# A change to a kernel

A Trainium2 kernel in Tile. Each change is traced through the code before it is run; then its result is given, and at the end why.

## The inputs

From the reference program:

~~~python
D_MODEL = 1024
BATCH = 1
SEQ = 2048
DEPTH = 2
N_MEM = 256
BLOCK_Q = 128
MIX_WIDTH = D_MODEL
MEM_WIDTH = D_MODEL // 4
MAIN_WIDTH = MIX_WIDTH - MEM_WIDTH
MEM_HEADS = 4
MEM_DIM = MEM_WIDTH // MEM_HEADS
MLA_V = 64
MLA_HEADS = MAIN_WIDTH // MLA_V
MLA_NOPE = 64
MLA_ROPE = 32
MLA_QK = MLA_NOPE + MLA_ROPE
Q_LORA = 384
KV_LORA = 256
ROPE_THETA = 10000.0
MAX_POS_OFFSET = 4096
FOX_DIM = 64
FOX_HEADS = MAIN_WIDTH // FOX_DIM
EPS = 1e-6
N_A = (DEPTH + 1) // 2
N_B = DEPTH // 2
A_IN = Q_LORA + KV_LORA + MLA_ROPE + MEM_WIDTH + MIX_WIDTH
B_IN = 3 * MAIN_WIDTH + FOX_HEADS + MEM_WIDTH + MIX_WIDTH
kernel_name = "hybrid_mla_fox_memory_trunk"
_drawn_inputs = setup_inputs
def setup_inputs(seed: int = 0) -> dict:
    key = jax.random.key(seed)
    ks = jax.random.split(key, 16)
    f32 = jnp.float32
    def nrm(k, shape, fan_in):
        return jax.random.normal(k, shape, f32) * (fan_in ** -0.5)
    def gain(k, shape):
        return 1.0 + 0.01 * jax.random.normal(k, shape, f32)
    x = jax.random.normal(ks[0], (BATCH, SEQ, D_MODEL), f32)
    mem = jax.random.normal(ks[1], (BATCH, N_MEM, D_MODEL), f32)
    positions = (jax.random.randint(ks[2], (BATCH, 1), 0, MAX_POS_OFFSET, dtype=jnp.int32)
                 + jnp.arange(SEQ, dtype=jnp.int32)[None, :])
    return {
        "x": x,
        "mem": mem,
        "positions": positions,
        "norm_pre": gain(ks[3], (DEPTH, D_MODEL)),
        "norm_post": gain(ks[4], (DEPTH, D_MODEL)),
        "mem_norm": gain(ks[5], (D_MODEL,)),
        "w_mem_kv": nrm(ks[6], (DEPTH, D_MODEL, 2 * MEM_WIDTH), D_MODEL),
        "w_out": nrm(ks[7], (DEPTH, MIX_WIDTH, D_MODEL), MIX_WIDTH),
        "w_in_a": nrm(ks[8], (N_A, D_MODEL, A_IN), D_MODEL),
        "q_norm_a": gain(ks[9], (N_A, Q_LORA)),
        "kv_norm_a": gain(ks[10], (N_A, KV_LORA)),
        "w_q_up_a": nrm(ks[11], (N_A, Q_LORA, MLA_HEADS * MLA_QK), Q_LORA),
        "w_kv_up_a": nrm(ks[12], (N_A, KV_LORA, MLA_HEADS * (MLA_NOPE + MLA_V)), KV_LORA),
        "w_in_b": nrm(ks[13], (N_B, D_MODEL, B_IN), D_MODEL),
        "b_f": jax.random.uniform(ks[14], (N_B, FOX_HEADS), f32, 1.0, 4.0),
    }
def setup_inputs(seed=0):
    import zlib
    import numpy as np
    out = dict(_drawn_inputs(seed))
    spreads = {}
    factors = {'norm_pre': 3.072,
     'norm_post': 5.169,
     'mem_norm': 6.571,
     'q_norm_a': 7.62,
     'kv_norm_a': 4.515}
    for name, (base, spread) in spreads.items():
        noise = np.random.default_rng([zlib.crc32(name.encode()), seed]).standard_normal(out[name].shape)
        drawn = base * np.exp(spread * noise) if base else spread * noise
        out[name] = __import__('jax').numpy.asarray(drawn.astype(out[name].dtype))
    for name, factor in factors.items():
        out[name] = (out[name] * factor).astype(out[name].dtype)
    return out
~~~

## The kernel

This version passes the check below. Parts that the changes do not touch are left out, as marked.

~~~python
import math
from contextlib import ExitStack
import numpy as np
import concourse.bass as bass
import concourse.bass_isa as bass_isa
import concourse.tile as tile
from concourse import mybir
from concourse._compat import with_exitstack
F32 = mybir.dt.float32
F32R = mybir.dt.float32r
F16 = mybir.dt.float16
BF16 = mybir.dt.bfloat16
I32 = mybir.dt.int32
AF = mybir.ActivationFunctionType
ALU = mybir.AluOpType
AX = mybir.AxisListType
PSUM = bass.MemoryType.PSUM
DRAM = bass.MemoryType.DRAM
P = 128
D = 1024
S = 2048
NT = S // P
KC = D // P
G = 512
NG = S // G
HEADS = 12
DH = 64
NOPE = 64
ROPE = 32
QK = NOPE + ROPE
QL = 384
KVL = 256
NMEM = 256
MEMW = 256
# ... lines 35 to 40 stand in the diff
B_Q, B_K, B_V, B_F, B_QM, B_GATE = 0, 768, 1536, 2304, 2316, 2572
class Trunk:
    def __init__(self, tc, ins, out):
        self.tc, self.nc, self.i, self.out = tc, tc.nc, ins, out
        self.alt = 0
    def hi(self, eng, out, in_, scale=1.0):
        nc = self.nc
        if eng == "act":
            nc.scalar.activation(out, in_, AF.Copy, scale=scale)
        elif eng == "dve":
            if isinstance(scale, float) and scale == 1.0:
                nc.vector.tensor_copy(out, in_)
            else:
                nc.vector.tensor_scalar(out, in_, scale, None, op0=ALU.mult)
        else:
            nc.gpsimd.tensor_scalar(out, in_, scale, 0.0, op0=ALU.mult, op1=ALU.add)
    def lo(self, eng, out, in_, hi, scale=1.0):
        nc = self.nc
        e = nc.vector if eng == "dve" else nc.gpsimd
        if hi.dtype == F32R:
            hi = hi.bitcast(F32)
        if isinstance(scale, float) and scale == 1.0:
            e.tensor_tensor(out=out, in0=in_, in1=hi, op=ALU.subtract)
        else:
            e.scalar_tensor_tensor(out=out, in0=in_, scalar=scale, in1=hi, op0=ALU.mult, op1=ALU.subtract)
    def evac(self, out, in_):
        self.alt ^= 1
        if self.alt:
            self.nc.scalar.activation(out, in_, AF.Copy)
        else:
            self.nc.vector.tensor_copy(out, in_)
    def rstd(self, pool, ssq, n, width, bufs=None):
        nc = self.nc
        v = pool.tile([P, width], F32, name="rs_v", tag="rs_v", bufs=bufs)
        s = pool.tile([P, width], F32, name="rs_s", tag="rs_s", bufs=bufs)
        r = pool.tile([P, width], F32, name="rs_r", tag="rs_r", bufs=bufs)
        t = pool.tile([P, width], F32, name="rs_t", tag="rs_t", bufs=bufs)
        o = pool.tile([P, width], F32, name="rs_o", tag="rs_o", bufs=bufs)
        nc.vector.tensor_scalar(v, ssq, 1.0 / n, EPS, op0=ALU.mult, op1=ALU.add)
        nc.scalar.activation(s, v, AF.Sqrt)
        nc.vector.reciprocal(r, s)
        nc.vector.tensor_tensor(out=t, in0=r, in1=r, op=ALU.mult)
        nc.vector.tensor_tensor(out=t, in0=t, in1=v, op=ALU.mult)
        nc.vector.tensor_scalar(t, t, -0.5, 1.5, op0=ALU.mult, op1=ALU.add)
        nc.vector.tensor_tensor(out=o, in0=r, in1=t, op=ALU.mult)
        return o
    def mm3(self, out, pairs, start=True, stop=True):
        nc = self.nc
        n = len(pairs)
        for i, (a, b) in enumerate(pairs):
            nc.tensor.matmul(out, lhsT=a, rhs=b, start=start and i == 0, stop=stop and i == n - 1)
    def constants(self, ctx):
        tc, nc, i = self.tc, self.nc, self.i
        cp = ctx.enter_context(tc.tile_pool(name="consts", bufs=1))
        self.cp = cp
        idf = cp.tile([P, P], F32, name="idf")
        nc.gpsimd.memset(idf, 0.0)
        nc.gpsimd.affine_select(out=idf, in_=idf, compare_op=ALU.not_equal, fill=1.0, base=0,
                                pattern=[[-1, P]], channel_multiplier=1)
        idr = cp.tile([P, P], F32R, name="idr")
        nc.vector.tensor_copy(idr, idf)
        idb = cp.tile([P, P], BF16, name="idb")
        nc.vector.tensor_copy(idb, idf)
        mqk = cp.tile([P, P], BF16, name="mqk")
        nc.gpsimd.memset(mqk, 0.0)
        nc.gpsimd.affine_select(out=mqk, in_=mqk, compare_op=ALU.is_ge, fill=NEG, base=0,
                                pattern=[[-1, P]], channel_multiplier=1)
        mkq = cp.tile([P, P], BF16, name="mkq")
        nc.gpsimd.memset(mkq, 0.0)
        nc.gpsimd.affine_select(out=mkq, in_=mkq, compare_op=ALU.is_ge, fill=NEG, base=0,
                                pattern=[[1, P]], channel_multiplier=-1)
        ones = cp.tile([P, P], F32, name="ones")
        nc.gpsimd.memset(ones, 1.0)
        self.idf, self.idr, self.idb, self.mqk, self.mkq, self.ones = idf, idr, idb, mqk, mkq, ones
        dp = ctx.enter_context(tc.tile_pool(name="scratch", bufs=1, space=DRAM))
        self.dp = dp
        self.qs = [dp.tile([P, S], F32, name=f"qs{c}") for c in range(6)]
        self.ks = [dp.tile([P, S], F32, name=f"ks{c}") for c in range(6)]
# ... lines 119 to 125 left out
        self.fr = dp.tile([HEADS, 1 + 2 * NG, S], F32R, name="frd")
        self.vs = [dp.tile([S, HEADS * DH], F32, name=f"vs{l}") for l in range(2)]
        self.qms = [[dp.tile([P, S], F32, name=f"qms{l}_{c}") for c in range(2)] for l in range(2)]
        self.gs = [[dp.tile([P, S], F32, name=f"gs{l}_{c}") for c in range(KC)] for l in range(2)]
        self.kms = [[dp.tile([P, NMEM], F32, name=f"kms{l}_{c}") for c in range(2)] for l in range(2)]
# ... lines 131 to 134 left out
    def norm_t(self, pools, src, gain, hi_out, lo_out, sizes=D):
        nc = self.nc
        xp, sp, pp = pools
# ... lines 138 to 145 left out
        for half in range(2):
            pt = pp.tile([P, 4, P], F32, name="npt", tag="npt")
            for j in range(4):
                c = half * 4 + j
                nc.tensor.transpose(pt[:, j, :], xn[:, c * P:(c + 1) * P], self.idf)
            h = hi_out[:, half * 4:half * 4 + 4, :]
            self.hi("act", h, pt)
            self.lo("dve", lo_out[:, half * 4:half * 4 + 4, :], pt, h)
    def mem_kv(self):
        tc, nc, i = self.tc, self.nc, self.i
        with tc.tile_pool(name="mk", bufs=1) as mp, tc.tile_pool(name="mkx", bufs=2) as xp, \
             tc.tile_pool(name="mks", bufs=2) as sp, \
             tc.tile_pool(name="mkp", bufs=2, space=PSUM) as pp, \
             tc.tile_pool(name="mkp2", bufs=2, space=PSUM) as p2:
# ... lines 160 to 166 left out
            for l in range(2):
# ... lines 168 to 171 left out
                for c in range(KC):
                    self.hi("pool", wh[:, c, :], w[:, c, :])
                    self.lo("dve", wl[:, c, :], w[:, c, :], wh[:, c, :])
# ... lines 175 to 192 left out
    def rope_tables(self, tp, pp):
# ... lines 194 to 206 left out
        two_pi = 2.0 * math.pi
        parts, rest = [], two_pi
        for bits in (5, 13, 21):
            c = math.floor(rest * 2.0 ** bits) / 2.0 ** bits
            parts.append(c)
            rest -= c
        parts.append(float(np.float32(rest)))
        magic = 1.5 * 2.0 ** 23
        pi = float(np.nextafter(np.float32(math.pi), np.float32(0.0)))
        for g in range(NG):
# ... lines 217 to 222 left out
            for which, dst in (("cos", self.cos), ("sin", self.sin)):
# ... lines 224 to 232 left out
                if which == "cos":
                    nc.vector.tensor_scalar(r, r, math.pi / 2, None, op0=ALU.add)
# ... lines 235 to 238 left out
                else:
                    nc.scalar.activation(o, r, AF.Sin, scale=col[:, 1:2])
                nc.sync.dma_start(out=dst[:, sl], in_=o)
    def chunk_w(self, wp, wsrc, cols, eng_lo="pool"):
        nc = self.nc
        n = sum(b - a for a, b in cols)
        w = wp.tile([P, KC, P], F32, name="cw", tag="cw")
        off = 0
        for a, b in cols:
            nc.sync.dma_start(out=w[:, :, off:off + b - a], in_=wsrc[:, a:b].rearrange("(c p) n -> p c n", p=P))
            off += b - a
# ... lines 250 to 252 left out
        self.lo(eng_lo, wl[:, :, 0:n], w[:, :, 0:n], wh[:, :, 0:n])
        return wh, wl, n
    def proj_chunk(self, wp, stp, pp, wsrc, cols, hn, sink):
        wh, wl, n = self.chunk_w(wp, wsrc, cols)
        st = stp.tile([P, S], F32, name="pst", tag="pst")
        for g in range(NG):
# ... lines 259 to 271 left out
    def prologue(self, hp, src, l):
        tc, nc, i = self.tc, self.nc, self.i
        hn = []
        for g in range(NG):
            hh = hp.tile([P, KC, G], F32R, name=f"hh{g}")
            hl = hp.tile([P, KC, G], F32R, name=f"hl{g}")
            hn.append((hh, hl))
        with tc.tile_pool(name="prx", bufs=2) as xp, tc.tile_pool(name="prs", bufs=3) as sp, \
             tc.tile_pool(name="prp", bufs=3, space=PSUM) as pp, tc.tile_pool(name="prg", bufs=1) as gp:
# ... lines 281 to 287 left out
    def proj_a(self):
        tc, nc, i = self.tc, self.nc, self.i
        w = i["w_in_a"][0]
        with tc.tile_pool(name="hn", bufs=1) as hp:
            hn = self.prologue(hp, lambda t: i["x"][0, t * P:(t + 1) * P, :], 0)
            with tc.tile_pool(name="pw", bufs=2) as wp, tc.tile_pool(name="pst", bufs=2) as stp, \
                 tc.tile_pool(name="rt", bufs=1) as tp, \
                 tc.tile_pool(name="pp", bufs=6, space=PSUM) as pp:
# ... lines 296 to 318 left out
    def up_a(self):
        tc, nc, i = self.tc, self.nc, self.i
        with tc.tile_pool(name="uw", bufs=1) as up, tc.tile_pool(name="uwr", bufs=2) as rp, \
             tc.tile_pool(name="uc", bufs=2) as cpool, tc.tile_pool(name="us", bufs=2) as sp, \
             tc.tile_pool(name="ust", bufs=3) as stp, \
             tc.tile_pool(name="upp", bufs=5, space=PSUM) as pp, tc.tile_pool(name="ups", bufs=1, space=PSUM) as pss, \
             tc.tile_pool(name="upv", bufs=2, space=PSUM) as pv:
# ... lines 326 to 332 left out
            W = {}
            for nm, n, kc in (("qn", 768, 3), ("qr", 384, 3), ("qs", 384, 3), ("kn", 768, 2), ("kv", 768, 2)):
                W[nm] = [(up.tile([P, n], F32R, name=f"w{nm}h{c}"), up.tile([P, n], F32R, name=f"w{nm}l{c}"))
                         for c in range(kc)]
            hr = ROPE // 2
            for c in range(3):
                w = rp.tile([P, HEADS, QK], F32, name="uwq", tag="uw")
                nc.sync.dma_start(out=w.rearrange("p h d -> p (h d)"), in_=i["w_q_up_a"][0, c * P:(c + 1) * P, :])
                for nm, segs, d in (("qn", ((0, NOPE, 0),), NOPE), ("qr", ((NOPE, ROPE, 0),), ROPE),
                                    ("qs", ((NOPE + hr, hr, 0), (NOPE, hr, hr)), ROPE)):
                    h, lo = (x.rearrange("p (h d) -> p h d", d=d) for x in W[nm][c])
                    for a, n, o in segs:
                        self.hi("act", h[:, :, o:o + n], w[:, :, a:a + n])
                        self.lo("dve" if nm != "qs" else "pool", lo[:, :, o:o + n], w[:, :, a:a + n], h[:, :, o:o + n])
            for c in range(2):
                w = rp.tile([P, HEADS, NOPE + DH], F32, name="uwk", tag="uw")
                nc.sync.dma_start(out=w.rearrange("p h d -> p (h d)"), in_=i["w_kv_up_a"][0, c * P:(c + 1) * P, :])
                for nm, a in (("kn", 0), ("kv", NOPE)):
                    h, lo = (x.rearrange("p (h d) -> p h d", d=DH) for x in W[nm][c])
                    self.hi("pool", h, w[:, :, a:a + DH])
                    self.lo("dve", lo, w[:, :, a:a + DH], h)
            for g in range(NG):
# ... lines 355 to 360 left out
                for c in range(5):
                    self.hi("act", ch[:, c, :], c32[:, c, :], scale=gq[:, c:c + 1])
                    self.lo("dve", cl[:, c, :], c32[:, c, :], ch[:, c, :], scale=gq[:, c:c + 1])
                rs = []
                for nm, lo_c, hi_c, n in (("q", 0, 3, QL), ("k", 3, 5, KVL)):
                    acc = sp.tile([P, G], F32, name="uacc" + nm, tag="uacc" + nm, bufs=1)
                    nc.gpsimd.tensor_tensor(out=acc, in0=c32[:, lo_c, :], in1=c32[:, lo_c, :], op=ALU.mult)
                    for c in range(lo_c + 1, hi_c):
                        t = sp.tile([P, G], F32, name="usq", tag="usq")
                        nc.gpsimd.tensor_tensor(out=t, in0=c32[:, c, :], in1=c32[:, c, :], op=ALU.mult)
                        nc.gpsimd.tensor_tensor(out=acc, in0=acc, in1=t, op=ALU.add)
                    ps = pss.tile([P, G], F32, name="uss", tag="uss")
                    nc.tensor.matmul(ps, lhsT=self.ones, rhs=acc, start=True, stop=True)
                    v = self.rstd(sp, ps, n, G, bufs=1)
                    r = sp.tile([P, G], F32, name="ur" + nm, tag="ur" + nm)
                    nc.gpsimd.tensor_scalar(r, v, 1.0, 0.0, op0=ALU.mult, op1=ALU.add)
                    rs.append(r)
# ... lines 378 to 382 left out
                def up_mm(nm, m, lo_c):
                    ps = pp.tile([P, G], F32, name="upp", tag="upp")
                    prs = []
                    for c in range(len(W[nm])):
                        h, lo = W[nm][c]
                        ms = slice(m * P, (m + 1) * P)
                        prs += [(h[:, ms], ch[:, lo_c + c, :]), (h[:, ms], cl[:, lo_c + c, :]), (lo[:, ms], ch[:, lo_c + c, :])]
# ... lines 390 to 396 left out
                for m in range(3):
                    pr = up_mm("qr", m, 0)
# ... lines 399 to 411 left out
                for t in range(4):
# ... lines 413 to 418 left out
                    for n in range(2):
# ... lines 420 to 422 left out
                        for c in range(2):
                            h, lo = W["kv"][c]
                            prs += [(ch[:, 3 + c, tsl], h[:, ns]), (ch[:, 3 + c, tsl], lo[:, ns]), (cl[:, 3 + c, tsl], h[:, ns])]
                        self.mm3(ps, prs)
                        nc.scalar.activation(st[:, ns], ps, AF.Copy, scale=rt)
                    nc.sync.dma_start(out=self.vs[0][g * G + t * P:g * G + (t + 1) * P, :], in_=st)
    def proj_b(self):
# ... lines 430 to 432 left out
        with tc.tile_pool(name="hn", bufs=1) as hp, tc.tile_pool(name="fl", bufs=1) as fp:
            hn = self.prologue(hp, lambda t: self.h1[t], 1)
            fl = fp.tile([P, NT, HEADS], F32, name="flog")
            with tc.tile_pool(name="vw", bufs=2) as wp, tc.tile_pool(name="vst", bufs=3) as stp, \
                 tc.tile_pool(name="vpp", bufs=6, space=PSUM) as pp:
                for ch in range(3):
# ... lines 439 to 443 left out
                    for c in range(KC):
                        self.hi("pool", wh[:, c], wr[:, c])
                        self.lo("pool" if ch else "dve", wl[:, c], wr[:, c], wh[:, c])
                    for t in range(NT):
                        hh, hl = hn[t // 4]
                        o = slice((t % 4) * P, (t % 4) * P + P)
                        ps = pp.tile([P, VW], F32, name="vps", tag="vps")
                        self.mm3(ps, [pr for c in range(KC) for pr in (
                            (hh[:, c, o], wh[:, c]), (hh[:, c, o], wl[:, c]), (hl[:, c, o], wh[:, c]))])
                        nv = min(VW, HEADS * DH - ch * VW)
                        st = stp.tile([P, VW], F32, name="vst", tag="vst")
                        self.evac(st[:, 0:nv], ps[:, 0:nv])
                        nc.sync.dma_start(out=self.vs[1][t * P:(t + 1) * P, ch * VW:ch * VW + nv], in_=st[:, 0:nv])
                        if nv < VW:
                            nc.vector.tensor_copy(fl[:, t, :], ps[:, nv:VW])
            with tc.tile_pool(name="pw", bufs=2) as wp, tc.tile_pool(name="pst", bufs=2) as stp, \
                 tc.tile_pool(name="ft", bufs=1) as tp, tc.tile_pool(name="pp", bufs=5, space=PSUM) as pp, \
                 tc.tile_pool(name="fpp", bufs=2, space=PSUM) as fpp:
                for c in range(6):
                    self.proj_plain(wp, stp, pp, w, B_K + c * P, self.kbs[c], hn)
                    if c == 0:
                        self.forget(tp, fpp, fl)
                for c in range(6):
                    self.proj_plain(wp, stp, pp, w, B_Q + c * P, self.qbs[c], hn)
                for c in range(2):
                    self.proj_plain(wp, stp, pp, w, B_QM + c * P, self.qms[1][c], hn)
                for c in range(KC):
                    self.proj_gate(wp, stp, pp, w, B_GATE + c * P, self.gs[1][c], hn)
    def forget(self, tp, fpp, fl):
        nc, i = self.nc, self.i
        bf = tp.tile([P, HEADS], F32, name="fbf")
        self.bcast_row(bf, i["b_f"][0])
        nf = NT * HEADS
        z = tp.tile([P, NT, HEADS], F32, name="fz")
        nc.vector.tensor_tensor(out=z, in0=fl, in1=bf[:, None, :].to_broadcast([P, NT, HEADS]), op=ALU.add)
        a = tp.tile([P, NT, HEADS], F32, name="fa")
        nc.vector.tensor_scalar(a, z, -1.0, None, op0=ALU.mult)
        nc.vector.tensor_tensor(out=a, in0=a, in1=z, op=ALU.min)
        e = tp.tile([P, NT, HEADS], F32, name="fe")
        nc.scalar.activation(e, a, AF.Exp)
        nc.scalar.activation(e, e, AF.Ln, bias=1.0)
        nc.vector.tensor_scalar(z, z, 0.0, None, op0=ALU.min)
        lf = tp.tile([P, NT, HEADS], F32, name="flf")
        nc.vector.tensor_tensor(out=lf, in0=z, in1=e, op=ALU.subtract)
        cum = tp.tile([P, NT, HEADS], F32, name="fcum")
        nc.vector.memset(cum[:, 0, :], 0.0)
        for t in range(1, NT):
            nc.vector.tensor_tensor(out=cum[:, t, :], in0=cum[:, t - 1, :], in1=lf[:, t - 1, :], op=ALU.add)
        tri = tp.tile([P, P], F32, name="ftri")
        nc.gpsimd.memset(tri, 1.0)
        nc.gpsimd.affine_select(out=tri, in_=tri, compare_op=ALU.is_ge, fill=0.0, base=0,
                                pattern=[[1, P]], channel_multiplier=-1)
        F = tp.tile([HEADS, S], F32, name="fF")
        for g in range(NG):
            ps = fpp.tile([HEADS, G], F32, name="fps", tag="fps")
            for j in range(4):
                t = g * 4 + j
                o = ps[:, j * P:(j + 1) * P]
                nc.tensor.matmul(o, lhsT=lf[:, t, :], rhs=tri, start=True, stop=False)
                nc.tensor.matmul(o, lhsT=cum[:, t, :], rhs=self.ones, start=False, stop=True)
            nc.vector.tensor_copy(F[:, g * G:(g + 1) * G], ps)
        one = tp.tile([HEADS, G], F32R, name="fone")
        nc.vector.tensor_copy(one, self.ones[0:HEADS, 0:1].to_broadcast([HEADS, G]))
        for b in range(NG):
            sl = slice(b * G, (b + 1) * G)
            nc.gpsimd.dma_start(out=self.fr[:, 0, sl], in_=one)
            for g in range(NG):
                d = tp.tile([HEADS, G], F32, name="fd", tag="fd")
                nc.vector.tensor_scalar(d, F[:, sl], F[:, g * G:g * G + 1], -math.sqrt(DH), op0=ALU.subtract, op1=ALU.mult)
                dh = tp.tile([HEADS, G], F32R, name="fdh", tag="fdh", bufs=2)
                nc.vector.tensor_copy(dh, d)
                dl = tp.tile([HEADS, G], F32R, name="fdl", tag="fdl", bufs=2)
                self.lo("dve", dl, d, dh)
                nc.gpsimd.dma_start(out=self.fr[:, 1 + 2 * g, sl], in_=dh)
                nc.gpsimd.dma_start(out=self.fr[:, 2 + 2 * g, sl], in_=dl)
    def attention(self, l, y):
        tc, nc = self.tc, self.nc
        with ExitStack() as ctx:
            e = ctx.enter_context
            pools = dict(
                kr=e(tc.tile_pool(name="a_kr", bufs=1)), k=e(tc.tile_pool(name="a_k", bufs=2)),
# ... lines 525 to 552 stand in the diff
                for g in range(NG):
                    units.append(("mla" if l == 0 else "fox", h, g, st))
            for h in range(MEMH):
                st = {}
# ... lines 557 to 582 stand in the diff
        self.nk = {"mla": 4 * (g + 1), "fox": 4 * (g + 1), "mem": NMEM // P}[kind]
        self.scale = QK ** -0.5 if kind == "mla" else DH ** -0.5
        self.causal = kind != "mem"
    def load(self):
        K, nc, l, h, g, st = self.K, self.K.nc, self.l, self.h, self.g, self.st
        ap = K.ap
        sl = slice(g * G, (g + 1) * G)
        r = slice((h % 2) * DH, (h % 2) * DH + DH)
        if not st:
            self.load_head()
        if self.kind == "mla":
# ... lines 594 to 601 stand in the diff
            self.nmrow = qh[QK:QK + 1]
            self.passes = [((kh, QK + 1), (qh, QK + 1)), ((kl, QK), (qh, QK)), ((kh, QK), (ql, QK))]
            self.mx_ops = ((qh, QK), (kh, QK))
        else:
            src = K.qbs[h // 2] if self.kind == "fox" else K.qms[l][h // 2]
# ... lines 607 to 622 stand in the diff
            self.nmrow = qb[DH:DH + 1]
            self.passes = [((ka, P), (qa, P)), ((kb, nb), (qb, nb))]
    def load_head(self):
        K, nc, l, h, st = self.K, self.K.nc, self.l, self.h, self.st
        ap = K.ap
        r = slice((h % 2) * DH, (h % 2) * DH + DH)
        n = self.nk_all()
        if self.kind == "mla":
            kr = ap["kr"].tile([QK, S], F32, name="kraw", tag="kraw")
            nc.sync.dma_start(out=kr[0:NOPE], in_=K.ks[h // 2][r, :])
            nc.sync.dma_start(out=kr[NOPE:QK], in_=K.krs)
            kh = ap["k"].tile([QK + 1, S], F32R, name="kh", tag="kh")
            kl = ap["k"].tile([QK, S], F32R, name="kl", tag="kl")
            nc.vector.tensor_copy(kh[QK:QK + 1], K.ones[0:1, 0:1].to_broadcast([1, S]))
            for b in range(NG):
                sl = slice(b * G, (b + 1) * G)
                K.hi("pool", kh[0:QK, sl], kr[:, sl])
                K.lo("pool", kl[:, sl], kr[:, sl], kh[0:QK, sl])
            st["k"] = (kh, kl)
            vsrc = K.vs[l]
        else:
            w = n * P
            src = K.kbs[h // 2] if self.kind == "fox" else K.kms[l][h // 2]
            nb = DH + 1 + (2 * NG if self.kind == "fox" else 0)
            kr = ap["kr"].tile([P, w], F32, name="kraw", tag="kraw")
            nc.sync.dma_start(out=kr[0:DH], in_=src[r, :])
            nc.sync.dma_start(out=kr[DH:P], in_=src[r, :])
            ka = ap["k"].tile([P, w], F32R, name="kh", tag="kh")
            kb = ap["k"].tile([nb, w], F32R, name="kl", tag="kl")
            if self.kind == "fox":
                nc.gpsimd.dma_start(out=kb[DH:nb], in_=K.fr[h])
            else:
                nc.vector.tensor_copy(kb[DH:DH + 1], K.ones[0:1, 0:1].to_broadcast([1, w]))
            for b in range(max(1, w // G)):
                sl = slice(b * G, min((b + 1) * G, w))
                K.hi("pool", ka[:, sl], kr[:, sl])
                K.hi("dve", kb[0:DH, sl], kr[0:DH, sl])
                K.lo("pool", ka[DH:P, sl], kr[DH:P, sl], ka[DH:P, sl])
            st["k"] = (ka, kb)
            vsrc = K.vs[l] if self.kind == "fox" else K.vms[l]
        v = ap["v"].tile([P, n, DH], F32, name="vraw", tag="vraw")
        nc.sync.dma_start(out=v, in_=vsrc[:, h * DH:(h + 1) * DH].rearrange("(t p) d -> p t d", p=P))
        m = ap["s"].tile([P, 1], F32, name="vm", tag="vm")
        nc.vector.tensor_reduce(out=m, in_=v.rearrange("p t d -> p (t d)"), axis=AX.X, op=ALU.max, apply_absolute_value=True)
        ma = ap["s"].tile([P, 1], F32, name="vma", tag="vma")
        nc.gpsimd.partition_all_reduce(ma, m, channels=P, reduce_op=bass_isa.ReduceOp.max)
        nc.vector.tensor_scalar(ma, ma, 1.0e-30, None, op0=ALU.max)
        e = ap["s"].tile([P, 1], F32, name="ve", tag="ve")
        nc.vector.tensor_scalar(e.bitcast(I32), ma.bitcast(I32), 0x7F800000, None, op0=ALU.bitwise_and)
        sc = ap["s"].tile([P, 1], F32, name="vsc", tag="vsc")
        nc.vector.reciprocal(sc, e)
        nc.vector.tensor_scalar(sc, sc, 2.0 ** 14, None, op0=ALU.mult)
        iv = ap["s"].tile([P, 1], F32, name="viv", tag="viv")
        nc.vector.tensor_scalar(iv, e, 2.0 ** -14, None, op0=ALU.mult)
        vh = ap["v"].tile([P, n, DH + 2], F16, name="vh", tag="vh")
        vl = ap["v"].tile([P, n, DH], F16, name="vl", tag="vl")
        nc.gpsimd.memset(vh[:, :, DH:DH + 2], 1.0)
        K.hi("pool", vh[:, :, 0:DH], v, scale=sc)
        K.lo("dve", vl, v, vh[:, :, 0:DH], scale=sc)
        st["v"] = (vh, vl, iv)
    def nk_all(self):
        return NT if self.causal else NMEM // P
# ... lines 685 to 734 stand in the diff
                steps.append([(j, 0, 0, G, False), (j + 1, G, 0, G, False)])
            d = 4 * g
            steps.append([(d, 0, 0, G, True), (d + 1, G, P, G - P, True), (d + 3, 2 * G - P, 3 * P, P, True)])
            steps.append([(d + 2, 0, 2 * P, 2 * P, True)])
        else:
            steps.append([(0, 0, 0, G, False), (1, G, 0, G, False)])
# ... lines 741 to 778 stand in the diff
        vh, vl, _ = self.st["v"]
        if self.pv is None:
            self.pv = K.ap["pv"].tile([P, 4, DH + 1], F32, name="pv", tag="pv")
        for kt, off, q0, w, diag in blocks:
            for t in range(q0 // P, 4):
                o = off + t * P - q0
                for i, (p, v, n) in enumerate(((ph, vh, DH + 1), (ph, vl, DH), (pl, vh, DH + 1))):
                    nc.tensor.matmul(self.pv[:, t, 0:n], lhsT=p[:, o:o + P], rhs=v[:, kt, 0:n],
                                     start=self.first, stop=False, skip_group_check=True)
                    self.first = False
    def finish(self):
        K, nc, g, h = self.K, self.K.nc, self.g, self.h
        ap = K.ap
        iv = self.st["v"][2]
        r = ap["s"].tile([P, 4], F32, name="r4", tag="r4")
        nc.vector.reciprocal(r, self.pv[:, :, DH])
        col = (h if self.causal else HEADS + h) * DH
        nc.vector.scalar_tensor_tensor(out=self.y[:, 4 * g:4 * g + 4, col:col + DH], in0=self.pv[:, :, 0:DH], scalar=iv,
                                       in1=r[:, :, None].to_broadcast([P, 4, DH]), op0=ALU.mult, op1=ALU.mult)
def out_proj(K, l, y, resid, dst):
    tc, nc, i = K.tc, K.nc, K.i
    with tc.tile_pool(name="ow", bufs=1) as wp, tc.tile_pool(name="owr", bufs=2) as rp, \
         tc.tile_pool(name="ox", bufs=2) as xp, tc.tile_pool(name="os", bufs=3) as sp, \
         tc.tile_pool(name="opt", bufs=4, space=PSUM) as pt_, tc.tile_pool(name="opo", bufs=2, space=PSUM) as po:
        gain = wp.tile([P, D], F32, name="ogain")
        K.bcast_row(gain, i["norm_post"][l])
        W = []
        for c in range(KC):
            w = rp.tile([P, D], F32, name="ow", tag="ow")
            nc.sync.dma_start(out=w, in_=i["w_out"][l, c * P:(c + 1) * P, :])
            wh = wp.tile([P, D], F32R, name=f"owh{c}")
            wl = wp.tile([P, D], F32R, name=f"owl{c}")
            K.hi("act" if c % 2 else "dve", wh, w)
            K.lo("pool" if c % 2 else "dve", wl, w, wh)
            W.append((wh, wl))
        for t in range(NT):
            if t % 2 == 0:
                gt = xp.tile([P, KC, 2 * P], F32, name="ogt", tag="ogt")
                for c in range(KC):
                    nc.sync.dma_start(out=gt[:, c, :], in_=K.gs[l][c][:, t * P:(t + 2) * P])
            h = xp.tile([P, D], F32, name="oh", tag="oh")
            nc.sync.dma_start(out=h, in_=resid(t))
            zh = xp.tile([P, KC, P], F32R, name="ozh", tag="ozh")
            zl = xp.tile([P, KC, P], F32R, name="ozl", tag="ozl")
            for half in range(2):
                hs = slice(half * 4, half * 4 + 4)
                pt = pt_.tile([P, 4, P], F32, name="opt", tag="opt")
                for j in range(4):
                    c = half * 4 + j
                    nc.tensor.transpose(pt[:, j, :], y[:, t, c * P:(c + 1) * P], K.idf)
                z = xp.tile([P, 4, P], F32, name="oz", tag="oz")
                nc.vector.tensor_tensor(out=z, in0=pt, in1=gt[:, hs, (t % 2) * P:(t % 2) * P + P], op=ALU.mult)
                K.hi("act", zh[:, hs, :], z)
                K.lo("pool", zl[:, hs, :], z, zh[:, hs, :])
            ps = po.tile([P, D], F32, name="ops", tag="ops")
            for n in range(2):
                ns = slice(n * G, (n + 1) * G)
                K.mm3(ps[:, ns], [pr for c in range(KC) for pr in (
                    (zh[:, c, :], W[c][0][:, ns]), (zh[:, c, :], W[c][1][:, ns]), (zl[:, c, :], W[c][0][:, ns]))])
            sq = xp.tile([P, D], F32, name="osq", tag="osq", bufs=1)
            ssq = sp.tile([P, 1], F32, name="ossq", tag="ossq")
            nc.scalar.activation(sq, ps, AF.Square, accum_out=ssq)
            r = K.rstd(sp, ssq, D, 1)
            o = xp.tile([P, D], F32, name="oo", tag="oo")
            nc.vector.scalar_tensor_tensor(out=o, in0=ps, scalar=r, in1=gain, op0=ALU.mult, op1=ALU.mult)
            nc.vector.tensor_tensor(out=o, in0=o, in1=h, op=ALU.add)
            nc.sync.dma_start(out=dst(t), in_=o)
@with_exitstack
def trunk_kernel(ctx, tc, ins, out):
    K = Trunk(tc, ins, out)
    K.constants(ctx)
    K.mem_kv()
    K.proj_a()
    K.up_a()
    with tc.tile_pool(name="ya", bufs=1) as yp:
        y = yp.tile([P, NT, D], F32, name="ya")
        K.attention(0, y)
        out_proj(K, 0, y, lambda t: ins["x"][0, t * P:(t + 1) * P, :], lambda t: K.h1[t])
    K.proj_b()
    with tc.tile_pool(name="yb", bufs=1) as yp:
# ... lines 859 to 877 left out
~~~

## The check

Each version is built for the chip and then run in the instruction-level simulator with its race detector on. The run must end, and the outputs must be finite and agree with the reference within bounds. A version can fail by a data race, a semaphore race, a deadlock, NaN or inf, wrong values, a read of memory that it has not written, or a refusal by the build. The simulator fills memory that was never written with NaN and refuses most reads of bytes that still belong to an earlier tile. Tile gives a tile its slot at its first write; tiles of one tag take their slots in the order in which the code first writes them, while other ready work may be reordered; a deadlock over slots is found when the kernel is built. The race detector takes semaphore waits and drains, with what follows from them, as order. Queue order serves between TensorE's matmuls and transposes, except in the row-tile case below; on another engine it does not order a compute instruction's write after an earlier compute instruction's read, whatever the distance. It also counts as data races, when nothing orders them, two engines on one PSUM bank and 32-partition quadrant, reads included; two matmuls from different row tiles of one tiling mode into one bank and quadrant; and two Pool instructions in which different Q7 cores both read or both write the same 16 partitions, the cores being counted from each operand's start partition. A wait on an engine's compute instruction covers its earlier compute instructions. Most reads of SBUF or PSUM bytes last written under another tensor's name are refused, padding included.

## Change 1, to the kernel above

~~~diff
--- before.py
+++ after.py
@@ -35,6 +35,8 @@
 MEMH = 4
 EPS = 1e-6
 THETA = 10000.0
+LEAD = 3.0
+LAG = 2
 LOGP = 8.0 * math.log(2.0)
 NEG = -1.0e30
 A_CQ, A_CKV, A_KR, A_QM, A_GATE = 0, 384, 640, 672, 928
@@ -525,28 +527,31 @@
                 q=e(tc.tile_pool(name="a_q", bufs=2)), v=e(tc.tile_pool(name="a_v", bufs=2)),
                 p=e(tc.tile_pool(name="a_p", bufs=3)), s=e(tc.tile_pool(name="a_s", bufs=3)),
                 c=e(tc.tile_pool(name="a_c", bufs=1)),
-                ps=e(tc.tile_pool(name="a_ps", bufs=2, space=PSUM)),
+                ps=e(tc.tile_pool(name="a_ps", bufs=4, space=PSUM)),
                 pm=e(tc.tile_pool(name="a_pm", bufs=2, space=PSUM)),
                 pv=e(tc.tile_pool(name="a_pv", bufs=2, space=PSUM)),
             )
             self.ap = pools
             if l == 1:
                 self.qm_t, self.qb_t = [], []
-                ind = pools["c"].tile([1 + 2 * NG, NG, G], F32, name="ind")
-                nc.gpsimd.memset(ind, 1.0)
+                inds = []
                 for g in range(NG):
+                    ind = pools["q"].tile([1 + 2 * NG, G], F32, name="ind", tag="qh", bufs=5)
+                    nc.gpsimd.memset(ind, 1.0)
                     for lo_b, hi_b in ((-(1 + 2 * g), 0), (0, 2 + 2 * g)):
                         cm = 1 if lo_b else -1
                         base = lo_b if lo_b else hi_b
-                        nc.gpsimd.affine_select(out=ind[:, g, :], in_=ind[:, g, :], compare_op=ALU.is_ge, fill=0.0,
+                        nc.gpsimd.affine_select(out=ind, in_=ind, compare_op=ALU.is_ge, fill=0.0,
                                                 base=base, pattern=[[0, G]], channel_multiplier=cm)
+                    inds.append(ind)
+                for g in range(2 * NG):
+                    qb = pools["c"].tile([DH + 1 + 2 * NG, G], F32R, name=f"qb{g}")
+                    nc.vector.tensor_copy(qb[DH:DH + 1 + 2 * NG, :], inds[g % NG])
+                    self.qb_t.append(qb)
                 for g in range(NG):
                     qm = pools["c"].tile([DH + 1 + 2 * NG, G], F32R, name=f"qm{g}")
-                    qb = pools["c"].tile([DH + 1 + 2 * NG, G], F32R, name=f"qb{g}")
-                    for t in (qm, qb):
-                        nc.vector.tensor_copy(t[DH:DH + 1 + 2 * NG, :], ind[:, g, :])
+                    nc.vector.tensor_copy(qm[DH:DH + 1 + 2 * NG, :], inds[g])
                     self.qm_t.append(qm)
-                    self.qb_t.append(qb)
             units = []
             for h in range(HEADS):
                 st = {}
@@ -557,26 +562,50 @@
                 for g in range(NG):
                     units.append(("mem", h, g, st))
             objs = [Unit(self, l, y, *u) for u in units]
-            n = len(objs)
-            objs[0].load()
-            objs[1].load()
-            for _ in objs[0].max_steps():
-                pass
-            objs[0].nm()
-            for u in range(n):
-                if u + 2 < n:
-                    objs[u + 2].load()
-                nxt = list(objs[u + 1].max_closures()) if u + 1 < n else []
-                steps = objs[u].main_closures()
-                k = 0
-                for si, s in enumerate(steps):
-                    want = math.ceil(len(nxt) * (si + 1) / len(steps))
-                    while k < want:
-                        nxt[k]()
-                        k += 1
-                    s()
-                if u + 1 < n:
-                    objs[u + 1].nm()
+            run_units(objs)
+def run_units(objs):
+    n = len(objs)
+    maxq = []
+    for u, o in enumerate(objs):
+        for f, c in o.max_closures():
+            maxq.append((u, f, c))
+        maxq.append((u, o.nm, 0.0))
+    start, t = [], 0.0
+    need = [0.0] * n
+    for u, f, c in maxq:
+        need[u] += c
+    acc, lead = 0.0, 0.0
+    for u, o in enumerate(objs):
+        start.append(t)
+        acc += need[u]
+        lead = max(lead, acc - t)
+        t += sum(c for _, c in o.main_closures())
+    lead += LEAD
+    loaded = 0
+    k = 0
+    done = 0.0
+    pend = []
+    def advance(main, target):
+        nonlocal k, done, loaded
+        while k < len(maxq) and (maxq[k][0] <= main or done <= target and maxq[k][0] <= main + 3):
+            u, f, c = maxq[k]
+            while loaded < min(n, u + 2):
+                objs[loaded].load()
+                loaded += 1
+            f()
+            done += c
+            k += 1
+    def flush(keep):
+        while len(pend) > keep:
+            pend.pop(0)()
+    t = 0.0
+    for u, o in enumerate(objs):
+        for f, c in o.main_closures():
+            advance(u, t + lead)
+            f(pend)
+            flush(LAG)
+            t += c
+    flush(0)
 class Unit:
     def __init__(self, K, l, y, kind, h, g, st):
         self.K, self.l, self.y, self.kind, self.h, self.g, self.st = K, l, y, kind, h, g, st
@@ -594,8 +623,8 @@
             q = ap["q"].tile([QK, G], F32, name="qraw", tag="qraw")
             nc.sync.dma_start(out=q[0:NOPE], in_=K.qs[h // 2][r, sl])
             nc.sync.dma_start(out=q[NOPE:QK], in_=K.qrs[h // 4][(h % 4) * ROPE:(h % 4 + 1) * ROPE, sl])
-            qh = ap["q"].tile([QK + 1, G], F32R, name="qh", tag="qh", bufs=3)
-            ql = ap["q"].tile([QK, G], F32R, name="ql", tag="ql", bufs=3)
+            qh = ap["q"].tile([QK + 1, G], F32R, name="qh", tag="qh", bufs=5)
+            ql = ap["q"].tile([QK, G], F32R, name="ql", tag="ql", bufs=5)
             K.hi("pool", qh[0:QK], q)
             K.lo("pool", ql, q, qh[0:QK])
             kh, kl = st["k"]
@@ -607,16 +636,19 @@
             q = ap["q"].tile([P, G], F32, name="qraw", tag="qraw")
             nc.sync.dma_start(out=q[0:DH], in_=src[r, sl])
             nc.sync.dma_start(out=q[DH:P], in_=src[r, sl])
-            qa = ap["q"].tile([P, G], F32R, name="qh", tag="qh", bufs=3)
+            qa = ap["q"].tile([P, G], F32R, name="qh", tag="qh", bufs=5)
             K.hi("pool", qa, q)
             ka, kb = st["k"]
             if self.kind == "fox":
-                qb, qm = K.qb_t[g], K.qm_t[g]
+                qb, qm = K.qb_t[g + NG * (h % 2)], K.qm_t[g]
                 K.hi("pool", qm[0:DH], q[0:DH])
                 nb = DH + 1 + 2 * NG
                 self.mx_ops = ((qm, nb), (kb, nb))
             else:
-                qb = ap["q"].tile([DH + 1, G], F32R, name="ql", tag="ql", bufs=3)
+                if l == 1:
+                    qb = K.qb_t[g + NG * (h % 2)]
+                else:
+                    qb = ap["q"].tile([DH + 1, G], F32R, name="ql", tag="ql", bufs=5)
                 nb = DH + 1
                 self.mx_ops = ((qa, DH), (kb, DH))
             K.lo("pool", qb[0:DH], q[0:DH], qa[0:DH])
@@ -685,50 +717,42 @@
     def max_closures(self):
         K, nc, g = self.K, self.K.nc, self.g
         ap = K.ap
-        (q, qr), (k, kr) = self.mx_ops
-        self.mx = ap["s"].tile([P, 4, 2], F32, name="mx", tag="mx")
-        nchunk = (self.nk * P + 2 * G - 1) // (2 * G)
-        self.nchunk = nchunk
         out = []
         for t in range(4):
             nk = (4 * g + t + 1 if self.causal else self.nk) * P
-            def f(t=t, nk=nk):
-                for c in range((nk + 2 * G - 1) // (2 * G)):
-                    w = min(2 * G, nk - c * 2 * G)
-                    ps = ap["pm"].tile([P, 2 * G], F32, name="pm", tag="pm", bufs=1)
-                    for a in range(0, w, G):
-                        b = min(a + G, w)
-                        k0 = c * 2 * G + a
-                        diag = self.causal and k0 + b - a == nk
-                        nc.tensor.matmul(ps[:, a:b], lhsT=q[0:qr, t * P:(t + 1) * P], rhs=k[0:kr, k0:k0 + b - a],
-                                         start=True, stop=not diag)
-                        if diag:
-                            nc.tensor.matmul(ps[:, b - P:b], lhsT=K.idb, rhs=K.mqk, start=False, stop=True)
+            for c in range((nk + G - 1) // G):
+                def f(t=t, nk=nk, c=c):
+                    (q, qr), (k, kr) = self.mx_ops
+                    if t == 0 and c == 0:
+                        self.mx = ap["s"].tile([P, 4, NG], F32, name="mx", tag="mx", bufs=4)
+                        if self.causal and g:
+                            nc.gpsimd.memset(self.mx, -3.0e38)
+                    w = min(G, nk - c * G)
+                    diag = self.causal and c * G + w == nk
+                    ps = ap["pm"].tile([P, G], F32, name="pm", tag="pm")
+                    nc.tensor.matmul(ps[:, 0:w], lhsT=q[0:qr, t * P:(t + 1) * P], rhs=k[0:kr, c * G:c * G + w],
+                                     start=True, stop=not diag)
+                    if diag:
+                        nc.tensor.matmul(ps[:, w - P:w], lhsT=K.idb, rhs=K.mqk, start=False, stop=True)
                     nc.vector.tensor_reduce(out=self.mx[:, t, c:c + 1], in_=ps[:, 0:w], axis=AX.X, op=ALU.max)
-                if nchunk == 2 and nk <= 2 * G:
-                    nc.vector.tensor_copy(self.mx[:, t, 1:2], self.mx[:, t, 0:1])
-            out.append(f)
+                out.append((f, 0.065 + 0.00104 * min(G, nk - c * G)))
+        self.nchunk = g + 1 if self.causal else 1
         return out
-    def max_steps(self):
-        for f in self.max_closures():
-            yield f()
     def nm(self):
         K, nc = self.K, self.K.nc
         ap = K.ap
         nm = ap["s"].tile([P, 4], F32R, name="nm", tag="nm")
         m = self.mx[:, :, 0]
-        if self.nchunk == 2:
-            m2 = ap["s"].tile([P, 4], F32, name="mx2", tag="mx2")
-            nc.vector.tensor_tensor(out=m2, in0=m, in1=self.mx[:, :, 1], op=ALU.max)
-            m = m2
+        if self.nchunk > 1:
+            m = ap["s"].tile([P, 4], F32, name="mx2", tag="mx2")
+            nc.vector.tensor_reduce(out=m, in_=self.mx[:, :, 0:self.nchunk], axis=AX.X, op=ALU.max)
         nc.vector.tensor_scalar(nm, m, -1.0, LOGP / self.scale, op0=ALU.mult, op1=ALU.add)
-        ps = ap["pm"].tile([1, G], F32, name="pn", tag="pm", bufs=1)
+        ps = ap["pm"].tile([1, G], F32, name="pn", tag="pm")
         for t in range(4):
             nc.tensor.matmul(ps[:, t * P:(t + 1) * P], lhsT=nm[:, t:t + 1], rhs=K.idr, start=True, stop=True)
         nc.scalar.activation(self.nmrow, ps, AF.Copy)
     def main_closures(self):
         g = self.g
-        tiles = []
         steps = []
         if self.causal:
             for j in range(0, 4 * g, 2):
@@ -741,38 +765,40 @@
         self.pv = None
         self.first = True
         out = []
-        pend = []
-        def flush(keep):
-            while len(pend) > keep:
-                self.pv_step(*pend.pop(0))
-        for s in steps:
-            def f(s=s):
-                pend.append(self.s_step(s))
-                flush(1)
-            out.append(f)
-        def fin():
-            flush(0)
-            self.finish()
-        out.append(fin)
+        for j, s in enumerate(steps):
+            def f(pend, s=s, last=j == len(steps) - 1):
+                r = self.s_step(s)
+                def after():
+                    self.pv_step(*r)
+                    if last:
+                        self.finish()
+                pend.append(after)
+            out.append((f, 0.065 + 0.00104 * sum(b[3] for b in s)))
         return out
     def s_step(self, blocks):
         K, nc = self.K, self.K.nc
         ap = K.ap
-        ps = ap["ps"].tile([P, 2 * G], F32, name="ps", tag="ps")
-        for kt, off, q0, w, diag in blocks:
-            n = len(self.passes)
-            for i, ((k, kr), (q, qr)) in enumerate(self.passes):
-                nc.tensor.matmul(ps[:, off:off + w], lhsT=k[0:kr, kt * P:(kt + 1) * P], rhs=q[0:qr, q0:q0 + w],
-                                 start=i == 0, stop=i == n - 1 and not diag)
-            if diag:
-                nc.tensor.matmul(ps[:, off:off + P], lhsT=K.idb, rhs=K.mkq, start=False, stop=True)
+        pf = ap["p"].tile([P, 2 * G], F32, name="pf", tag="pf")
+        ph = ap["p"].tile([P, 2 * G], F16, name="ph", tag="ph", bufs=4)
+        pl = ap["p"].tile([P, 2 * G], F16, name="pl", tag="pl", bufs=4)
         w = max(b[1] + b[3] for b in blocks)
-        pf = ap["p"].tile([P, 2 * G], F32, name="pf", tag="pf")
-        nc.scalar.activation(pf[:, 0:w], ps[:, 0:w], AF.Exp, scale=self.scale)
-        ph = ap["p"].tile([P, 2 * G], F16, name="ph", tag="ph")
-        pl = ap["p"].tile([P, 2 * G], F16, name="pl", tag="pl")
+        for half in range(0, w, G):
+            ps = ap["ps"].tile([P, G], F32, name="ps", tag="ps")
+            for kt, off, q0, bw, diag in blocks:
+                if not half <= off < half + G:
+                    continue
+                o = off - half
+                n = len(self.passes)
+                for i, ((k, kr), (q, qr)) in enumerate(self.passes):
+                    nc.tensor.matmul(ps[:, o:o + bw], lhsT=k[0:kr, kt * P:(kt + 1) * P], rhs=q[0:qr, q0:q0 + bw],
+                                     start=i == 0, stop=i == n - 1 and not diag)
+                if diag:
+                    nc.tensor.matmul(ps[:, o:o + P], lhsT=K.idb, rhs=K.mkq, start=False, stop=True)
+            hw = min(G, w - half)
+            nc.scalar.activation(pf[:, half:half + hw], ps[:, 0:hw], AF.Exp, scale=self.scale)
         K.hi("act", ph[:, 0:w], pf[:, 0:w])
-        K.lo("dve", pl[:, 0:w], pf[:, 0:w], ph[:, 0:w])
+        K.cnt = getattr(K, "cnt", 0) + 1
+        K.lo("pool" if K.cnt % 4 == 0 else "dve", pl[:, 0:w], pf[:, 0:w], ph[:, 0:w])
         return blocks, ph, pl
     def pv_step(self, blocks, ph, pl):
         K, nc, g = self.K, self.K.nc, self.g
~~~

### Trace

1. The hunks, in order.
 - Constants `LEAD`, `LAG` are added.
 - `a_ps` goes from 2 to 4 buffers. For `l == 1`, `ind` becomes four `[9, 512]` F32 tiles under tag `qh` of the `q` pool, and `qb_t` grows from 4 to 8 tiles.
 - The unit loop becomes `run_units`: a queue of max closures, a list `pend` of delayed PV steps, and loads that run further ahead.
 - `qh` and `ql` go to `bufs=5`; fox, and mem in layer 1, take `qb_t[g + NG*(h%2)]`.
 - Max work is split into chunks of 512 in one-bank `pm` tiles; `mx` becomes `[P, 4, NG]` with 4 buffers, with a Pool memset.
 - `main_closures` hands PV and `finish` to `pend`; `s_step` uses one-bank `ps` tiles per half, `ph`/`pl` get 4 buffers, and every fourth `lo` goes to Pool.

2. PSUM. Before: `ps` 2×2 banks, `pm` 1×2, `pv` 2×1, total 8. After: `ps` 4×1, `pm` 2×1 (the explicit `bufs=1` is gone, the pool has 2), `pv` 2×1 (4·65·4 = 1040 bytes, padded to a bank). The total is 8, which is what the Trainium skill gives per partition. Each live tile has its own bank, so engines working on different tiles do not meet.

3. SBUF, in layer 1. `y` is 64 KiB, `kraw` 8, `kh`/`kl` 32, `qraw` 4, `qh` 10, `c` 12×2 = 24, `v` about 16.2, `p` 12+8+8 = 28. Together this is about 186 KiB, plus consts of about 3.3 KiB and small tiles. Layer 0 swaps 24 for a 10 KiB `ql`. The usable space is about 208 KiB; the margin is far above 5 KiB.

4. `ind`. `nc.gpsimd.memset(ind, 1.0)` covers all 9 partitions and 512 columns before the two selects. The bounds keep p ≥ 1+2g and p ≤ 2+2g, as before. The copies read `inds[g % NG]` for g = 0..7 and `inds[g]` for qm, all of it written under that tile. Four tiles fit five `qh` slots, and their readers are coded before any `qh` tile, so later `qh` tiles wait only for earlier code. Pool's accesses all start at partition 0, so core 0 owns partitions 0–8 in both uses.

5. Order within `run_units`. `max_closures` is called before any load: it uses `self.nk`, `g`, `causal`, all set in `__init__`, and `mx_ops` is now unpacked inside `f`. The main closures of each unit are built twice; the second call, at that unit's turn, resets `pv` and `first` before any of its PV steps. `pend` entries of the preceding unit belong to another object. `maxq[k][0] <= main or done <= target and ... <= main + 3` finishes all max and `nm` work of unit u before its first `s_step`. The queue starts by loading units 0 and 1; for max unit 60 it loads through 61; for unit 63 `min(n, u+2)` is 64.

6. How far ahead do loads go? Max unit ≤ main+3 loads ≤ main+4. Live `qh` tiles: main through main+4, five, with five slots. Unit main−1's last `s_step` is already coded, so its slot's release depends on earlier code. Same for `ql`. The 4-slot `mx` is used by one unit at a time up to `nm`.

7. Shared `qb_t`. Unit main+4 has the same g and the other head parity, hence another tile. Index g+4·(h%2) repeats after 8 units; unit main−4's reads precede that write in code, and Tile orders the write after them. Mem head 0 after fox head 11 continues the parity (1 then 0). Mem uses rows 0..64, with row 64 from `nm` and rows 0..63 from `lo`; the wider tile is not read. `qm_t[g]` is rewritten by unit main+4's load; the max closures of unit main, its former readers, are already emitted. This closes.

8. Heads. Load of unit 4h+4 (head h+1) can occur from main = 4h. `kh`/`kl` have 2 slots: head h−1's score steps are all emitted, so heads h and h+1 fit. But `pend` may still hold two PV steps of unit 4h−1, which read `vh`, `vl` of head h−1, also 2 slots. So the first write of head h+1's `vh` is coded before the last reads of head h−1's. Can this deadlock?

9. The new `vh` waits for the old tile's release, which depends on those late PV matmuls. They need `ph` and `pl`, written by score steps coded earlier, and a `pv` slot, freed by an earlier `finish`. None of those needs head h+1's V. Tags are first written in code order, but `pv`, `ph`, `pl`, `r4` have no predecessor stuck on the new `vh`; ready work on PE, ACT, DVE and Pool may pass the stalled memset. Nothing coded before the PV reads head h+1's V either: max work of unit 4h+4 needs main ≥ 4h+1, and it reads K only. No cycle forms. `viv` is read in `finish`: heads h−1, h, h+1 make three, with three slots.

10. Main pipeline slots. After each `f`, `flush(2)` leaves two pending steps; a new score step adds a third `ph`/`pl`, of four slots. `pf` is finished within its step. `pv` is allocated at the first PV step and read in `finish` at the last; PV steps are sequential per unit, so two slots suffice. `flush(0)` ends the last.

11. Max values. Chunks for t: ceil((4g+t+1)·128/512) = g+1 for every t of 0..3. At g=0, one chunk of 128..512; at g=3, t=0: three of 512 and one of 128. `nchunk = g + 1`, so every `mx[:, :, 0:nchunk]` element is written by the reduces, the memset being surplus. The diagonal test `c*G + w == nk` is true only for the last chunk; the mask lands on `w-P:w`, the last 128 keys. Mem: 256 keys, one chunk, `mx[:, :, 0]` written. The reduce over X gives `[P, 4]` from `[P, 4, nchunk]`, F32 in SBUF.

12. Scores. Step (0,512,896 with widths 512,384,128): half 0 takes offset 0; half 512 takes 512 at o=0 and 896 at o=384. Together these fill 512 columns. Each group ends, mask included, before the next `start` in that bank, and that only clears bits, not data, as the Trainium skill states for a zero region. Step (d+2): w=256, hw=256. Mem: two full halves. Each `exp` writes its part of `pf` before `hi` reads `pf[:, 0:w]`.

13. Pool `lo`: `pf`, `ph`, `pl` are SBUF, a subtract in fp32 with F16 output, legal there. All operands start at partition 0, so core k has the same 16 partitions. With `cnt % 4 == 0` and 4 slots, Pool tends to write the same slot, but PE reads lie between and Tile emits those waits. The Pool memset of `mx` precedes the DVE reduces by a tracked dependency.

14. Matmul row positions all start at partition 0; K of 64, 65, 73, 97, 128 are as before, and no new row tile appears.

15. Weighing. No fault survives. The riskiest new access is the V slot of head h+1 being claimed while head h−1's last PV steps are still to be coded; it closes because those steps need only `ph`, `pl` and `pv`, none depending on the new V. The next is `qb_t`, closed by `g + NG * (h % 2)` with `main + 3`. The forecast is that the version passes, with a slot deadlock as the leading alternative.

Verdict before the run: it passes the check (chance of passing: 83 in 100).

### Result

The version passed the check.

## Why change 1 passed

A near version deadlocked:

~~~text
DeadlockException: Deadlock detected!
Tile kl_35051 (needed by I-35052, InstTensorCopy from kernel.py::687) is waiting for a slot of tag 'kl' (without tag= or offset=, a tile's tag is its name) of pool 'a_k' (bufs=2); all of that tag's slots are held by kl_33413, kl_34393.
Tile kraw_35354 (needed by I-35355, InstDMACopy from kernel.py::680) is waiting for a slot of tag 'kraw' (without tag= or offset=, a tile's tag is its name) of pool 'a_kr' (bufs=1); all of that tag's slots are held by kraw_35047.
[cut]
~~~

From that version to this one:

~~~diff
--- before.py
+++ after.py
@@ -586,7 +586,7 @@
     done = 0.0
     pend = []
-    def advance(target):
+    def advance(main, target):
         nonlocal k, done, loaded
-        while k < len(maxq) and done <= target:
+        while k < len(maxq) and (maxq[k][0] <= main or done <= target and maxq[k][0] <= main + 3):
             u, f, c = maxq[k]
             while loaded < min(n, u + 2):
@@ -602,5 +602,5 @@
     for u, o in enumerate(objs):
         for f, c in o.main_closures():
-            advance(t + lead)
+            advance(u, t + lead)
             f(pend)
             flush(LAG)
~~~

The risky place is how far loads run ahead of the score and PV code. `advance` is gated by `maxq[k][0] <= main + 3`, and `while loaded < min(n, u + 2)` then loads at most unit main+4. With four units per head, that reaches only the next head. When head h+1's K tiles are written in code, head h-1's score steps are all written already, so the two `kh`/`kl` slots of pool `a_k` suffice. `qh` has five slots for main to main+4. The V tiles can overlap with head h-1's last two pending PV steps, which do not need the new V. The other clause, `maxq[k][0] <= main`, writes a unit's max and `nm` before its first score step.

The near version has only `done <= target`, a cost total with no limit in units or heads. Its message says a `kl` tile waits while "all of that tag's slots are held by" two earlier `kl` tiles, and a further `kraw` waits behind `bufs=1`. That is a third K generation requested while two are held. The waiting `kl` is likely a mem head's, whose first `kb` write is a vector `tensor_copy`. The edge that closes the cycle is not in the printed lines. The rule, tag slots held until every accessor has finished, comes from the message and Tile.

On a chip. No chip run of this version is shown, and a pass in the simulator leaves that open.

The trace in hindsight. The forecast was right. Steps 5 to 8 decided it: main+4 loaded units, five `qh` slots, the shared `qb_t`, two K slots. Recounted: 64 units, eight PSUM banks, about 186 KiB, g+1 max chunks and three `ph` tiles of four all hold. Step 14's list of K sizes omits 96 (`QK`), which alters nothing. The pass settles for the checker the doubts about V slots (steps 8 and 9) and shared `qb_t` (step 7). Step 9's reasoning that late readers may pass stalled loads rests on Tile reordering, and the near version's deadlock shows that such freedom has limits; step 15 ranked the V slot first, where the `main + 3` bound matters more.

To carry over. When a change lets loads run ahead by an estimated cost, count in units the furthest load against each tag's slots and against shared tiles such as `qb_t`, and check that a limit in units, not only in cost, keeps it to the generations those hold, or, as with V here, that the late readers of the old tile do not need the new one.
